# A change to a kernel

A Trainium2 kernel in raw Bass. Each change is traced through the code before it is run; then its result is given, and at the end why.

## The inputs

From the reference program:

~~~python
D_MODEL = 1024
BATCH = 1
SEQ = 512
DEPTH = 2
CTX_LEN = 256
GRID_W = 64
HEAD_DIM = 64
GLA_HEADS = 4
GLA_DK = 32
GLA_DV = 64
GLA_RANK = 16
GLA_TAU = 16.0
GLA_CHUNK = 64
NAT_HEADS = 4
NAT_WIN_ROWS = 8
NAT_WIN_COLS = 16
SWA_Q_HEADS = 8
SWA_KV_HEADS = 2
SWA_WINDOW = 128
SWA_BLOCK = SWA_WINDOW
ROPE_BASE = 10000.0
N_EXPERTS = 16
EXPERT_FF = 1024
CAPACITY_FACTOR = 2
NORM_EPS = 1e-6
GLA_WIDTH = GLA_HEADS * GLA_DV
NAT_WIDTH = NAT_HEADS * HEAD_DIM
SWA_WIDTH = SWA_Q_HEADS * HEAD_DIM
MIX_WIDTH = GLA_WIDTH + NAT_WIDTH + SWA_WIDTH
KV_WIDTHS = (GLA_HEADS * GLA_DK, GLA_WIDTH, GLA_RANK, GLA_RANK, NAT_WIDTH, NAT_WIDTH, SWA_KV_HEADS * HEAD_DIM, SWA_KV_HEADS * HEAD_DIM)
Q_WIDTHS = (GLA_HEADS * GLA_DK, GLA_WIDTH, NAT_WIDTH, SWA_WIDTH)
KV_WIDTH = sum(KV_WIDTHS)
IN_WIDTH = KV_WIDTH + sum(Q_WIDTHS)
kernel_name = 'hybrid_dit_gla_natten_swa_ecmoe'
_drawn_inputs = setup_inputs
def setup_inputs(seed: int = 0) -> dict:
    key = jax.random.key(seed)
    ks = jax.random.split(key, 18)
    def nrm(k, shape, scale):
        return jax.random.normal(k, shape, jnp.float32) * scale
    return {
        'x': nrm(ks[0], (BATCH, SEQ, D_MODEL), 1.0),
        'c': nrm(ks[1], (BATCH, D_MODEL), 1.0),
        'ctx': nrm(ks[2], (BATCH, CTX_LEN, D_MODEL), 1.0),
        'c_ctx': nrm(ks[3], (D_MODEL,), 1.0),
        'w_mod': nrm(ks[4], (DEPTH, D_MODEL, 6 * D_MODEL), 0.5 * D_MODEL ** -0.5),
        'b_mod': nrm(ks[5], (DEPTH, 6 * D_MODEL), 0.02),
        'norm_gains': 1.0 + nrm(ks[6], (DEPTH, 4, D_MODEL), 0.05),
        'w_in': nrm(ks[7], (DEPTH, D_MODEL, IN_WIDTH), D_MODEL ** -0.5),
        'w_out': nrm(ks[8], (DEPTH, MIX_WIDTH, D_MODEL), MIX_WIDTH ** -0.5),
        'gla_a_up': nrm(ks[9], (DEPTH, 2, GLA_RANK, GLA_HEADS * GLA_DK), GLA_RANK ** -0.5),
        'gla_a_bias': 1.0 + nrm(ks[10], (DEPTH, 2, GLA_HEADS * GLA_DK), 0.5),
        'gla_norm': 1.0 + nrm(ks[11], (DEPTH, GLA_DV), 0.05),
        'nat_rpb': nrm(ks[12], (DEPTH, NAT_HEADS, 2 * NAT_WIN_ROWS - 1, 2 * NAT_WIN_COLS - 1), 0.02),
        'swa_sink': nrm(ks[13], (DEPTH, SWA_Q_HEADS), 0.5),
        'w_router': nrm(ks[14], (DEPTH, D_MODEL, N_EXPERTS), D_MODEL ** -0.5),
        'w_gate': nrm(ks[15], (DEPTH, N_EXPERTS, D_MODEL, EXPERT_FF), D_MODEL ** -0.5),
        'w_up': nrm(ks[16], (DEPTH, N_EXPERTS, D_MODEL, EXPERT_FF), D_MODEL ** -0.5),
        'w_down': nrm(ks[17], (DEPTH, N_EXPERTS, EXPERT_FF, D_MODEL), EXPERT_FF ** -0.5),
    }
def setup_inputs(seed=0):
    import zlib
    import numpy as np
    out = dict(_drawn_inputs(seed))
    spreads = {}
    factors = {'nat_rpb': 8.0, 'swa_sink': 8.0}
    for name, (base, spread) in spreads.items():
        noise = np.random.default_rng([zlib.crc32(name.encode()), seed]).standard_normal(out[name].shape)
        drawn = base * np.exp(spread * noise) if base else spread * noise
        out[name] = __import__('jax').numpy.asarray(drawn.astype(out[name].dtype))
    for name, factor in factors.items():
        out[name] = (out[name] * factor).astype(out[name].dtype)
    return out
~~~

## The kernel

This version passes the check below. Parts that the changes do not touch are left out, as marked.

~~~python
import concourse.bass as bass
from concourse import mybir
from contextlib import ExitStack
P = 128
D = 1024
KC = D // P
LAT, CTX = 512, 256
TOK = LAT + CTX
NLT, NCT = LAT // P, CTX // P
NT = NLT + NCT
DEPTH = 2
GRID_W = 64
NAT_H, SWA_H, GLA_H = 4, 8, 4
NAT_ROWS, NAT_COLS = 8, 16
WINDOW = 128
HD = 64
DK, DV = 32, 64
TAU = 16.0
NE = 16
# ... lines 20 to 22 left out
NEG = -1e30
SCALE = HD ** -0.5
UNIT = 4096
RING = 4
MOD_UNITS, IN_UNITS, OUT_UNITS, FFN_UNITS = 12, 5, 2, 6 * NE
CW = CAP_L + CAP_C
SLOTS = 6
MOD_EARLY = 4
# ... lines 31 to 36 left out
MOD_SLOT = {1 + j * 7 // 4: MOD_EARLY + j for j in range(2 * MOD_UNITS - MOD_EARLY)}
# ... lines 38 to 40 left out
GK, GQ, NQ, NK, SK, SQ, AL = 0, 1, 2, 4, 6, 7, 11
NFM = 12
TM_GV, TM_NV, TM_SV, TM_GG = 0, 256, 512, 640
TMW = TM_GG + 256
C_ID, C_MF, C_MB, C_COS, C_SIN, C_ROT, C_HM, C_IOTA, C_SUM = 0, 128, 256, 384, 896, 1408, 1536, 1540, 1544
CONSTS = C_SUM + NE
P_BMOD, P_GAIN, P_AUP, P_AB, P_GG, P_SINK = 0, 96, 128, 256, 258, 322
PARAMS = P_SINK + SWA_H
UPT = NAT_H + SWA_H
PER = {"z": 2, "z_out": 2, "softplus": 2, "scan": 12, "totc": 2, "ke_arg": 2, "ke_exp": 2, "ke": 2,
       "tot_exp": 1, "keT": 3, "keT_out": 1, "dSm": 10, "dS": 5, "state": 10, "rope": 5, "rot": 5,
       "q_arg": 6, "q_exp": 6, "qk": 6, "gla_ms": 1, "gla_rms": 1, "gate_silu": 1, "gate_gain": 1,
# ... lines 53 to 60 stand in the diff
          "h_ctx": (KC, KC, KC, 0),
          "diag": (2, 2, 1, 1),
          "grow": (2, 2, 1, 1),
          "grow_out": (1, 1, 1, 1),
# ... lines 65 to 69 left out
def before(name, l, half):
    return sum(PASSES[name][:2 * l + (half == "f")])
def bass_hybrid_dit(nc, x_all, cvec, consts, band_d, iotarow_d, params_d, nat_bias, wstream, xkeep, pick_d, out):
# ... lines 73 to 76 left out
    AX = mybir.AxisListType.X
    V, S, T = nc.vector, nc.scalar, nc.tensor
    ctx = ExitStack()
    with ctx:
        def sb(name, n, dt=f32):
            return ctx.enter_context(nc.sbuf_tensor(name, [P, n], dt))
# ... lines 83 to 86 left out
        prm = sb("prm", DEPTH * PARAMS)
# ... lines 88 to 95 left out
        ps = ctx.enter_context(nc.psum_tensor("ps", [P, 8 * 512], f32))
        def bank(b, n=512, at=0):
            return ps[:, b * 512 + at:b * 512 + at + n]
        def v3(ap, a):
            return ap.rearrange("p (a b) -> p a b", a=a)
        ident = cst[:, C_ID:C_ID + P]
        X = v3(big[:, 0:NT * D], NT)
        GROW = v3(big[:, NT * D:NT * D + 2 * D], 2)
        XN = v3(big[:, 8 * D:8 * D + NT * D], NT)
        FM = v3(big[:, 0:NFM * TOK], NFM)
        TM = v3(big[:, NFM * TOK:], NT)
        hTv = v3(hT[:, :], KC)
# ... lines 108 to 116 left out
        def w(at, n):
            return work[:, at:at + n]
        CUM = [w(0, TOK), w(TOK, TOK)]
        E = [w((2 + i) * TOK, TOK) for i in range(6)]
        STATE = [v3(w(8 * TOK + d * NT * 256, NT * 256), NT) for d in range(2)]
        GX = 8 * TOK + 2 * NT * 256
        KET = v3(w(GX, 12 * P), 12)
        A_SB = w(GX, 512)
        A_TMP = w(GX + 512, 512)
        QBLK = [w(q, 512) for q in (0, 512, 1024, GX + 1024)]
        KW = 5 * P
        SC = [w(384 * i, 384) for i in range(2)]
# ... lines 129 to 135 stand in the diff
        CS = w(0, 16)
        CTMP = w(16, 16)
        CS32 = v3(sb("silu_c", KC * 32)[:, :], KC)
        nsink = sb("nsink", DEPTH * SWA_H)[:, :]
        masks = sb("masks", 4 * P, mybir.dt.bfloat16)
        band_lo, ident_lo = masks[:, 0:3 * P], masks[:, 3 * P:4 * P]
        AFM = sb("route_stats", 16)[:, :]
# ... lines 143 to 168 left out
        def sem(name):
            if name not in sems:
                sems[name] = ctx.enter_context(nc.semaphore(name))
            return sems[name]
# ... lines 173 to 193 left out
        def n_items(l, upto):
            return sum({1: NT + 4, 2: NT}[u] if u in (1, 2) else len(fm_items(l, u)) for u in range(upto))
        def units(l):
            out_ = []
            for ti, t in enumerate(tiles(l)):
                for kind, h in [("n", h) for h in range(NAT_H)] + [("s", h) for h in range(SWA_H)]:
                    out_.append((ti, t, kind, h))
            return out_
        def by_column(ap, packed):
            if packed:
                return ap.rearrange("p (c r) -> p c r", r=LAT // GRID_W)
            return ap.rearrange("p (r c) -> p c r", c=GRID_W)
        def local_keys(t):
            if t >= NLT:
                return 0, 0
            a, b = max(t - 1, 0), min(t + 2, NLT)
            return a * P, (b - a) * P
# ... lines 211 to 217 stand in the diff
        COMB_BANKS, LAST_BANKS = (7, 0, 1), (0, 1, 2)
        block = ctx.enter_context(nc.Block())
        @block.sync
        def _(sp):
# ... lines 222 to 261 left out
        def _(pool):
# ... lines 263 to 267 left out
            pool.tensor_copy(ident_lo, ident).then_inc(sem("band_lo"), 1)
            pool.dma_start(v3(prm[:, :], DEPTH), params_d.rearrange("l p c -> p l c")).then_inc(sem("param_in"), 16)
            pool.memset(router, 0.0).then_inc(sem("router_zero"), 1)
            pool.memset(ones[:, :], 1.0).then_inc(sem("ones_set"), 1)
            for l in range(DEPTH):
                us = units(l)
# ... lines 274 to 278 left out
                pool.wait_ge(sem("gate_silu"), 1 + l * PER["gate_silu"])
                pool.wait_ge(sem("param_in"), 16)
                g0, n = l * PARAMS + P_GG, width(l) // P
                gates = TM[:, 0:n, TM_GG:TMW].rearrange("p t (h v) -> p t h v", h=GLA_H)
# ... lines 283 to 296 stand in the diff
                for n, u in enumerate(stts):
                    if n >= 4:
# ... lines 299 to 305 stand in the diff
                for i, t in enumerate(tiles(l)):
                    pool.wait_ge(sem("x_mid"), i + 1 + l * PER["x_mid"])
                    pool.wait_ge(sem("xn"), i + 1 + before("xn", l, "f"))
# ... lines 309 to 345 left out
        def _(act):
# ... lines 347 to 349 left out
            S.activation(CTMP[:, 0:16], CS, ACT.Exp, scale=-1.0).then_inc(sem("c_exp"), 1)
            def square(x, junk, out_, done):
                chain(S.activation(junk, x, ACT.Square, scale=D ** -0.5, accum_out=out_))
                S.activation(out_, out_, ACT.Sqrt, bias=EPS).then_inc(sem(done), 1)
            def norm_square(l, half, i, t):
# ... lines 355 to 359 left out
                elif half == "f":
                    act.wait_ge(sem("x_mid"), i + 1 + l * PER["x_mid"])
                square(X[:, t, :], XN[:, t, :], ss[:, NT + t:NT + t + 1], "sq")
            def norm_scale(l, half, i, t):
                act.wait_ge(sem("rms"), i + 1 + before("rms", l, half))
                S.activation(XN[:, t, :], X[:, t, :], ACT.Copy, scale=rs[:, NT + t:NT + t + 1]).then_inc(sem("xn"), 1)
            def h_ctx(l, half):
                s = 0 if half == "a" else 1
                act.wait_ge(sem("cols"), 2 * (2 * l + s) + 2)
                for k in range(KC):
                    act.wait_ge(sem("xT"), 2 * k + 2 + before("xT", l, half))
                    S.activation(hTv[:, k, LAT:TOK], bank(2 * (k % 2) + 1, CTX), ACT.Identity, scale=colv[:, s, 1, 0, k:k + 1],
                                 bias=colv[:, s, 1, 1, k:k + 1]).then_inc(sem("h_ctx"), 1)
            def project_out(l, unit, parts):
                n = n_items(l, unit)
                for dst, b, k, shape in parts:
                    act.wait_ge(sem("proj"), n + 1 + l * PER["proj"])
                    S.activation(dst, shape(bank(n % 4, k)), ACT.Copy).then_inc(sem("proj_out"), 1)
# ... lines 378 to 389 left out
            def gla_exps(l):
                for d in range(2):
# ... lines 392 to 394 left out
                    S.activation(E[2 + d], E[2 + d], ACT.Ln, bias=1.0).then_inc(sem("softplus"), 1)
            def gla_keys(l):
                for d in range(2):
                    act.wait_ge(sem("ke_arg"), d + 1 + l * PER["ke_arg"])
                    S.activation(E[d], E[d], ACT.Exp).then_inc(sem("ke_exp"), 1)
                act.wait_ge(sem("totc"), 2 + l * PER["totc"])
                S.activation(grs[:, 0:12], gss[:, 0:12], ACT.Exp).then_inc(sem("tot_exp"), 1)
                act.wait_ge(sem("keT"), 3 + l * PER["keT"])
                S.activation(w(GX, 12 * P), ps[:, 4 * 512:4 * 512 + 12 * P], ACT.Copy).then_inc(sem("keT_out"), 1)
            def gla_queries(l, j):
                if j >= 0:
                    e = E[j][:, 0:width(l)]
                    act.wait_ge(sem("q_arg"), j + 1 + l * PER["q_arg"])
                    S.activation(e, e, ACT.Exp).then_inc(sem("q_exp"), 1)
            def gla_gate(l):
                act.wait_ge(sem("proj_out"), n_items(l, 3) + l * PER["proj_out"])
                n = width(l) // P
                S.activation(TM[:, 0:n, TM_GG:TMW], TM[:, 0:n, TM_GG:TMW], ACT.Silu).then_inc(sem("gate_silu"), 1)
            def gla_rms(l):
                n = width(l) // P
                act.wait_ge(sem("gla_ms"), 1 + l * PER["gla_ms"])
                S.activation(grs[:, 0:4 * n], gss[:, 0:4 * n], ACT.Sqrt, scale=1.0 / DV, bias=EPS).then_inc(sem("gla_rms"), 1)
            def modrow(n):
                act.wait_ge(sem("modrow"), n + 1)
                S.activation(MODROW, bank(7), ACT.Copy).then_inc(sem("modrow_out"), 1)
            def attend(l):
                us = units(l)
                nt = width(l) // P
# ... lines 423 to 457 stand in the diff
                n = 2 if ctx_too else 1
                S.activation(big[:, NT * D:NT * D + n * D], ps[:, 4 * 512:4 * 512 + n * D], ACT.Copy)\
                    .then_inc(sem("grow_out"), 1)
            def post(l, half):
                ts = tiles(l)
                nxt = (l, "f") if half == "a" else (l + 1, "a")
                for i in range(len(ts) + 2):
                    if i < len(ts):
                        if half == "a":
                            act.wait_ge(sem("wo"), i + 1 + l * PER["wo"])
                            src = ps[:, (i % 2) * D:(i % 2) * D + D]
# ... lines 469 to 477 left out
            def ffn(l):
# ... lines 479 to 485 left out
                S.activation(RPART[:, 0:LAT], bank(6), ACT.Copy).then_inc(sem("router_sb"), 1)
                act.wait_ge(sem("logit_sub"), 1 + l * PER["logit_sub"])
                S.activation(LOG[:, 0:nt, :], LOG[:, 0:nt, :], ACT.Exp).then_inc(sem("logit_exp"), 1)
# ... lines 489 to 497 left out
                def picked(i, g):
                    act.wait_ge(sem("gather"), i * (3 if ctx_too else 2) + (g + 1 + l * PER["gather"]))
                    for k in range(4):
                        last = S.activation(XST[:, 4 * g + k, :, 0:CAP_L], v3(bank((7, 0)[g], P, k * P), 2), ACT.Identity,
                                            scale=colv[:, 1, 0, 0, 4 * g + k:4 * g + k + 1],
                                            bias=colv[:, 1, 0, 1, 4 * g + k:4 * g + k + 1])
                    if g:
                        last.then_inc(sem("xs"), 1)
                def expert(i, e, last_pair):
# ... lines 507 to 513 left out
                    S.activation(HT.rearrange("p (h j) c -> p h j c", h=2)[:, :, :, 0:CAP_L],
                                 bank(5).rearrange("p (j h c) -> p h j c", j=4, h=2), ACT.Copy).then_inc(sem("ht"), 1)
                    if ctx_too:
                        act.wait_ge(sem("hidT_c"), i * 2 + (e + 1))
                        S.activation(HT.rearrange("p (h j) c -> p h j c", h=2)[:, :, :, CAP_L:CW],
                                     bank(6).rearrange("p (j z h c) -> p z h j c", j=4, z=2, h=2)[:, 1], ACT.Copy).then_inc(sem("ht_c"), 1)
# ... lines 520 to 541 left out
                act.wait_ge(sem("modrow"), k + 1)
# ... lines 543 to 554 left out
                        .then_inc(sem("proj_out"), 1)
# ... lines 556 to 559 left out
                    S.activation(TM[:, t, TM_GV:TM_GV + m], bank(n % 4, m), ACT.Copy).then_inc(sem("proj_out"), 1)
# ... lines 561 to 563 left out
                    S.activation(TM[:, 2 * j:2 * j + 2, TM_NV:TM_SV], v3(bank(n % 4), 2), ACT.Copy).then_inc(sem("proj_out"), 1)
# ... lines 565 to 574 left out
                    S.activation(TM[:, t, TM_SV:TM_SV + m], bank(n % 4, m), ACT.Copy).then_inc(sem("proj_out"), 1)
# ... lines 576 to 588 left out
        def _(dve):
            link = Chain(dve, "dve_chain")
# ... lines 591 to 593 left out
            dve.wait_ge(sem("band_lo"), 1)
# ... lines 595 to 604 left out
            def mod_out(n0, n1):
                l, a, n = n0 // MOD_UNITS, 8 * (n0 % MOD_UNITS), 8 * (n1 - n0)
                dve.wait_ge(sem("param_in"), 16)
                dve.wait_ge(sem("modcol"), n1)
                V.tensor_tensor(modc[:, l * 96 + a:l * 96 + a + n], bank(6, n, 384 + a),
                                prm[:, l * PARAMS + P_BMOD + a:l * PARAMS + P_BMOD + a + n], ALU.add).then_inc(sem("mod_out"), 1)
                dve.wait_ge(sem("mod_out"), (MOD_EARLY, MOD_UNITS, 2 * MOD_UNITS).index(n1) + 1)
# ... lines 612 to 626 left out
            def gla_decay(l):
                p0 = l * PARAMS
                for d in range(2):
                    dve.wait_ge(sem("z"), d + 1 + l * PER["z"])
                    bias = prm[:, p0 + P_AB + d:p0 + P_AB + d + 1]
# ... lines 632 to 653 left out
                dve.wait_ge(sem("proj_out"), 2 + l * PER["proj_out"])
# ... lines 655 to 673 left out
            def rope(l):
                for i, b in enumerate([SK, SQ, SQ + 1, SQ + 2, SQ + 3]):
# ... lines 676 to 678 left out
                    V.tensor_tensor(FM[:, b, 0:LAT], FM[:, b, 0:LAT], A_TMP, ALU.add).then_inc(sem("rope"), 1)
                    dve.wait_ge(sem("rope"), i + 1 + l * PER["rope"])
            def gla_queries(l):
# ... lines 682 to 696 left out
                for d in range(2):
                    for i in range(3):
                        dve.wait_ge(sem("q_exp"), 3 * d + i + 1 + l * PER["q_exp"])
                        src = FM[:, GK, 0:n] if i == 1 else q
                        V.scalar_tensor_tensor(E[3 * d + i][:, 0:n], E[3 * d + i][:, 0:n], 1.0 if i == 1 else DK ** -0.5,
                                               src, ALU.mult, ALU.mult).then_inc(sem("qk"), 1)
                dve.wait_ge(sem("qk"), 6 + l * PER["qk"])
            def gla_out(l):
                hmb = cst[:, C_HM:C_HM + GLA_H].unsqueeze(2).broadcast_to([P, GLA_H, P])
                ts = tiles(l)
                def queries(i):
                    c = slice(ts[i] * P, (ts[i] + 1) * P)
                    for d in range(2):
                        V.tensor_tensor(v3(QBLK[2 * (i % 2) + d], GLA_H), E[3 * d][:, c].unsqueeze(1).broadcast_to([P, GLA_H, P]), hmb,
                                        ALU.mult).then_inc(sem("qblk"), 1)
# ... lines 712 to 715 left out
                for i in range(len(ts)):
                    if i + 1 < len(ts):
                        if i:
                            dve.wait_ge(sem("scores"), i + l * PER["scores"])
                        queries(i + 1)
                    dve.wait_ge(sem("scores"), i + 1 + l * PER["scores"])
# ... lines 722 to 726 left out
                    V.tensor_tensor(A_SB, A_SB, A_TMP, ALU.add).then_inc(sem("A"), 1)
# ... lines 728 to 732 left out
                link(V.tensor_tensor(sq, glao[:, 0:n], glao[:, 0:n], ALU.mult))
                V.reduce_sum(gss[:, 0:4 * nt], v3(sq, 4 * nt), AX).then_inc(sem("gla_ms"), 1)
                dve.wait_ge(sem("gla_rms"), 1 + l * PER["gla_rms"])
                link(V.reciprocal(grs[:, 0:4 * nt], grs[:, 0:4 * nt]))
                link(V.tensor_tensor(v3(glao[:, 0:n], 4 * nt), v3(glao[:, 0:n], 4 * nt),
                                     grs[:, 0:4 * nt].unsqueeze(2).broadcast_to([P, 4 * nt, DV]), ALU.mult))
                dve.wait_ge(sem("gate_gain"), 1 + l * PER["gate_gain"])
                V.tensor_tensor(v3(glao[:, 0:n], nt), v3(glao[:, 0:n], nt), TM[:, 0:nt, TM_GG:TMW], ALU.mult)\
                    .then_inc(sem("gla_o"), 1)
                dve.wait_ge(sem("gla_o"), 1 + l * PER["gla_o"])
# ... lines 743 to 804 stand in the diff
                    V.tensor_tensor(v3(DIAG[wch], KC), ident.unsqueeze(1).broadcast_to([P, KC, P]),
                                    gcol[:, 8 * wch:8 * wch + 8].unsqueeze(2).broadcast_to([P, KC, P]), ALU.mult)\
                        .then_inc(sem("diag"), 1)
            def post(l, half):
# ... lines 809 to 812 left out
                for i, t in enumerate(tiles(l)):
# ... lines 814 to 816 left out
                    link(V.reciprocal(rs[:, t:t + 1], ss[:, t:t + 1]))
                    src = ps[:, (i % 2) * D:(i % 2) * D + D] if half == "a" else ACC[:, t, :]
                    V.scalar_tensor_tensor(GAIN_X, src, rs[:, t:t + 1], GROW[:, 0 if t < NLT else 1, :], ALU.mult, ALU.mult)\
# ... lines 820 to 827 left out
                    V.tensor_tensor(X[:, t, :], X[:, t, :], GAIN_X, ALU.add).then_inc(sem(done), 1)
# ... lines 829 to 833 left out
            def route(l):
# ... lines 835 to 838 left out
                st = AFM
# ... lines 840 to 853 left out
                for r in range(CAP_L // 8):
                    sl = slice(8 * r, 8 * r + 8)
                    src, dst = a[r % 2], a[(r + 1) % 2]
# ... lines 857 to 860 left out
            def ffn(l):
# ... lines 862 to 889 left out
                def add(i):
# ... lines 891 to 953 left out
        def _(pe):
# ... lines 955 to 957 left out
            def mod_rows(n, ob):
                at = mod_at(n)
                u = v3(arrived(at), KC)
                for kc in range(KC):
                    j = kc % 4
                    last = T.matmul(ob[32 * j:32 * j + 32, :], CS32[:, kc, :], u[:, kc, :], start=kc < 4, stop=kc >= 4)
                last.then_inc(sem("modrow"), 1)
                pe.drain().then_inc(ring_used[lap(at)[0]], 1)
# ... lines 966 to 993 left out
                        pe.wait_ge(sem("proj_out"), n - 3 + l * PER["proj_out"])
# ... lines 995 to 1034 left out
            def gla_z(l):
                pe.wait_ge(sem("proj_out"), n_items(l, 1) + l * PER["proj_out"])
                aup = prm[:, l * PARAMS + P_AUP:l * PARAMS + P_AUP + P]
                for d in range(2):
                    r = slice(32 * d, 32 * d + 16)
                    T.matmul(bank(4 + d), aup[r, :], FM[r, AL, 0:LAT], start=True, stop=True)
                    T.matmul(bank(6 + d, CTX), aup[r, :], FM[r, AL, LAT:TOK], start=True, stop=True).then_inc(sem("z"), 1)
# ... lines 1042 to 1056 left out
            def rot(l, i):
                if i < 5:
                    b = [SK, SQ, SQ + 1, SQ + 2, SQ + 3][i]
                    if i == 0:
                        pe.wait_ge(sem("proj_out"), n_items(l, 4) + l * PER["proj_out"])
                    if i >= 2:
                        pe.wait_ge(sem("rope"), i - 1 + l * PER["rope"])
                    T.matmul(bank(6 + i % 2), cst[:, C_ROT:C_ROT + P], FM[:, b, 0:LAT], start=True, stop=True).then_inc(sem("rot"), 1)
            def gla_out(l):
                pe.wait_ge(sem("qk"), 6 + l * PER["qk"])
                pe.wait_ge(sem("proj_out"), n_items(l, 5) + l * PER["proj_out"])
                pe.wait_ge(sem("rope"), 5 + l * PER["rope"])
                ts = tiles(l)
                def scores(i):
                    pe.wait_ge(sem("qblk"), 2 * i + 2 + l * PER["qblk"])
                    if i >= 2:
                        pe.wait_ge(sem("A"), i - 1 + l * PER["A"])
                    for d in range(2):
                        last = T.matmul(bank((4, 0)[i % 2] + d), E[3 * d + 1][:, ts[i] * P:(ts[i] + 1) * P], QBLK[2 * (i % 2) + d],
                                        start=True, stop=True)
                    last.then_inc(sem("scores"), 1)
                scores(0)
                for i, t in enumerate(ts):
# ... lines 1080 to 1087 left out
                    for h in range(GLA_H):
                        last = T.matmul(bank(6 + i % 2, DV, h * DV), A_SB[:, h * P:(h + 1) * P], TM[:, t, TM_GV + h * DV:TM_GV + (h + 1) * DV],
                                        start=False, stop=h == GLA_H - 1)
                    last.then_inc(sem("o"), 1)
            def attend(l):
                us = units(l)
                nt = width(l) // P
                pe.wait_ge(sem("gla_o"), (l + 1) * PER["gla_o"])
                for k in range(2):
                    for t in range(nt):
# ... lines 1098 to 1169 stand in the diff
                    pe.wait_ge(sem("diag"), wch + 1 + before("diag", l, half))
                    for j in range(2):
                        last = T.matmul(bank(4 + 2 * wch + j), ones[:, :], DIAG[wch][:, j * 512:(j + 1) * 512], start=True, stop=True)
                    last.then_inc(sem("grow"), 1)
            def w_out(l):
                u = [v3(arrived(OUT_AT[l] + j), KC) for j in range(2)]
                for i, t in enumerate(tiles(l)):
                    if i >= 2:
                        pe.wait_ge(sem("y_used"), i - 1 + before("y_used", l, "a"))
                    for j in range(2):
                        for kc in range(KC):
                            last = T.matmul(bank(2 * (i % 2) + j), hTv[:, kc, t * P:(t + 1) * P], u[j][:, kc, :], start=kc == 0, stop=kc == KC - 1)
                    last.then_inc(sem("wo"), 1)
# ... lines 1183 to 1200 left out
            def ffn(l):
# ... lines 1202 to 1217 left out
                def combine(i, cs, wait_hid=None, banks=COMB_BANKS):
                    for c in cs:
# ... lines 1220 to 1222 left out
                        elif c == 1 and wait_hid is not None:
# ... lines 1224 to 1366 left out
def _layout(np, a):
# ... lines 1368 to 1379 left out
    for l in range(DEPTH):
        for k in range(MOD_UNITS):
            stream[mod_at(l * MOD_UNITS + k)] = rows(a["w_mod"][l][:, 512 * k:512 * (k + 1)]).reshape(P, UNIT)
        gk, gv, gaf, gab, nk, nv, sk, sv, gq, gg, nq, sq = (a["w_in"][l][:, at[i]:at[i + 1]] for i in range(12))
# ... lines 1384 to 1392 left out
        for j in range(2):
            wo = np.concatenate([a["w_out"][l][0:512], a["w_out"][l][512:][sq_order]], 0)
# ... lines 1395 to 1414 left out
    bias = np.full((DEPTH, NLT, NAT_H, P, 3 * P), NEG, f)
    for j in range(NLT):
        k0, k1 = max(j - 1, 0) * P, min(j + 2, NLT) * P
# ... lines 1418 to 1440 left out
~~~

## The check

Each version is built for the chip and then run in the instruction-level simulator with its race detector on. The run must end, and the outputs must be finite and agree with the reference within bounds. A version can fail by a data race, a semaphore race, a deadlock, NaN or inf, wrong values, a read of memory that it has not written, or a refusal by the build. The simulator fills memory that was never written with NaN and refuses most reads of bytes that still belong to an earlier tile. The race detector takes semaphore waits and drains, with what follows from them, as order. Queue order serves between TensorE's matmuls and transposes, except in the row-tile case below; on another engine it does not order a compute instruction's write after an earlier compute instruction's read, whatever the distance. It also counts as data races, when nothing orders them, two engines on one PSUM bank and 32-partition quadrant, reads included; two matmuls from different row tiles of one tiling mode into one bank and quadrant; and two Pool instructions in which different Q7 cores both read or both write the same 16 partitions, the cores being counted from each operand's start partition. A wait on an engine's compute instruction covers its earlier compute instructions. Most reads of SBUF or PSUM bytes last written under another tensor's name are refused, padding included.

## Change 1, to the kernel above

~~~diff
--- before.py
+++ after.py
@@ -53,8 +53,8 @@
        "gla_o": 1, "router_in": 1, "router_parts": 1, "router_sb": 1,
        "logits": 1, "logit_sub": 1, "logit_exp": 1, "aff": 1, "affT": 1, "picked": 1, "iota": 16,
        "proj": 2 * NT + 28, "proj_out": 2 * NT + 28, "qblk": 2 * NT, "scores": NT, "A": NT, "o": NT, "o_out": NT,
-       "s": UPT * NT, "max": UPT * NT, "exp": UPT * NT, "diagr": UPT * NT, "T": UPT * NT, "pt_out": UPT * NT,
-       "pv": UPT * NT // 2, "mix": UPT * NT // 2, "bias": 16 * NAT_H * NLT // 4, "wo": NT, "x_mid": NT,
+       "s": UPT * NT // 2, "max": UPT * NT, "exp": UPT * NT, "den": UPT * NT // 2, "recip": UPT * NT // 2, "T": UPT * NT,
+       "pt_even": UPT * NT // 2, "pt_odd": UPT * NT // 2, "pv": UPT * NT // 2, "mix": UPT * NT // 2, "bias": 16 * NAT_H * NLT // 4, "wo": NT, "x_mid": NT,
        "acc_zero": NT, "gather": 3 * PAIRS, "comb": PAIRS * 2 * NT, "acc": PAIRS * 2 * NT}
 PASSES = {"xT": (2 * KC, 2 * KC, 2 * KC, KC),
           "h_t": (KC, KC, KC, KC),
@@ -129,7 +129,8 @@
         PR = [w(768 + KW * i, KW) for i in range(2)]
         PT = [w(2048 + KW * i, KW) for i in range(4)]
         BIAS = [w(4608 + 384 * i, 384) for i in range(4)]
-        RDIAG = [w(6144 + P * i, P) for i in range(2)]
+        RBC = [w(6144 + P * i, P) for i in range(2)]
+        RWIDE = [w(7168 + P * i, P) for i in range(2)]
         AST = w(6400, 96)
         MODROW = w(6656, 512)
         BAND = w(4096, 3 * P)
@@ -211,7 +212,11 @@
         def score_place(u, nl):
             at_ = (2 * (u % 2) + 1) * 512
             return ps[:, at_ - nl:at_], ps[:, at_:at_ + CTX], ps[:, at_ - nl:at_ + CTX]
-        KEY_COPY = [(NK, GK), (NK + 1, GQ), (SK, AL)]
+        def pairs(l):
+            return len(units(l)) // 2
+        def stats(p):
+            at_ = 6400 + 16 * (p % 4)
+            return {n: w(at_ + 2 * i, 2) for i, n in enumerate(("both", "local", "neg", "local_sum", "sum", "sink", "den"))}
         F_ORD, B_ORD = [4, 5, 0, 1, 2, 3], [5, 4, 3, 2, 1, 0]
         def acc_total(l):
             return (l * NT + len(tiles(l))) * 2 * PAIRS
@@ -283,14 +288,6 @@
                 pool.tensor_tensor(gates, gates, prm[:, g0:g0 + DV].unsqueeze(1).unsqueeze(1).broadcast_to([P, n, GLA_H, DV]), ALU.mult)\
                     .then_inc(sem("gate_gain"), 1)
                 pool.wait_ge(sem("gate_gain"), 1 + l * PER["gate_gain"])
-                pool.wait_ge(sem("qk"), (l + 1) * PER["qk"])
-                pool.wait_ge(sem("rope"), (l + 1) * PER["rope"])
-                pool.wait_ge(sem("proj_out"), n_items(l, 5) + l * PER["proj_out"])
-                for i, (b, other) in enumerate(KEY_COPY):
-                    pool.tensor_copy(FM[64:P, other, :], FM[64:P, b, :]).then_inc(sem("key_copy"), 1)
-                    pool.memset(FM[0:64, other, :], 0.0).then_inc(sem("keys"), 1)
-                    pool.wait_ge(sem("key_copy"), 3 * l + i + 1)
-                    pool.memset(FM[64:P, b, :], 0.0).then_inc(sem("keys"), 1)
                 n = 0
                 pool.wait_ge(sem("gla_o"), 1 + l * PER["gla_o"])
                 stts = [u for u, x in enumerate(us) if x[2] == "n" and x[1] < NLT]
@@ -299,7 +296,7 @@
                         pool.wait_ge(sem("max"), stts[n - 4] + 1 + l * PER["max"])
                     nl = local_keys(us[u][1])[1]
                     pool.dma_start(BIAS[n % 4][:, 0:nl], nat_bias[l, us[u][1], us[u][3], :, 0:nl]).then_inc(sem(f"bias{n % 4}"), 16)
-                pool.wait_ge(sem("pv"), len(us) // 2 + l * PER["pv"])
+                pool.wait_ge(sem("pv"), pairs(l) + l * PER["pv"])
                 for t in tiles(l):
                     src = x_all if l == 0 else xkeep
                     pool.dma_start(X[:, t, :], src[t * P:(t + 1) * P, :]).then_inc(sem(f"x_back{t}"), 16)
@@ -423,35 +420,36 @@
                 act.wait_ge(sem("glaT"), l + 1)
                 S.activation(hTv[:, 0:2, 0:nt * P], v3(ps[:, 4 * 512:4 * 512 + 2 * TOK], 2)[:, :, 0:nt * P], ACT.Copy)\
                     .then_inc(sem("glaT_out"), 1)
-                for u in range(len(us) + 2):
-                    if u < len(us):
-                        ti, t, kind, h = us[u]
-                        k0, nl = local_keys(t)
-                        act.wait_ge(sem("max"), u + 1 + l * PER["max"])
-                        if u >= 2:
-                            act.wait_ge(sem("T"), u - 1 + l * PER["T"])
-                        st = AST[:, 8 * (u % 4):8 * (u % 4) + 8]
-                        local, context, both = score_place(u, nl)
+                for p in range(pairs(l) + 2):
+                    if p < pairs(l):
+                        st = stats(p)
+                        for j in range(2):
+                            u = 2 * p + j
+                            t, kind = us[u][1:3]
+                            nl = local_keys(t)[1]
+                            act.wait_ge(sem("max"), u + 1 + l * PER["max"])
+                            if p:
+                                act.wait_ge(sem("T"), u - 1 + l * PER["T"])
+                            local, context, both = score_place(u, nl)
+                            neg = st["neg"][:, j:j + 1]
+                            if kind == "s":
+                                last = S.activation(PR[j][:, 0:nl + CTX], both, ACT.Exp, bias=neg, scale=SCALE, accum_out=st["sum"][:, j:j + 1])
+                            else:
+                                if nl:
+                                    S.activation(PR[j][:, 0:nl], SC[j][:, 0:nl], ACT.Exp, bias=neg, accum_out=st["local_sum"][:, j:j + 1])
+                                last = S.activation(PR[j][:, nl:nl + CTX], context, ACT.Exp, bias=neg, scale=SCALE, accum_out=st["sum"][:, j:j + 1])
+                            last.then_inc(sem("exp"), 1)
                         if kind == "s":
-                            context = both
-                        elif nl:
-                            S.activation(PR[u % 2][:, 0:nl], SC[u % 2][:, 0:nl], ACT.Exp, bias=st[:, 2:3], accum_out=st[:, 4:5])
-                        if kind == "s":
-                            orig = h // 2 + 4 * (h % 2)
-                            S.activation(st[:, 6:7], prm[:, l * PARAMS + P_SINK + orig:l * PARAMS + P_SINK + orig + 1], ACT.Exp,
-                                         bias=st[:, 2:3])
-                        first = 0 if kind == "s" else nl
-                        S.activation(PR[u % 2][:, first:nl + CTX], context, ACT.Exp, bias=st[:, 2:3],
-                                     scale=SCALE, accum_out=st[:, 5:6]).then_inc(sem("exp"), 1)
-                    v = u - 1
-                    if 0 <= v < len(us):
+                            S.activation(st["sink"], st["sink"], ACT.Exp).then_inc(sem("den"), 1)
+                    if l == 0 and p - 2 in MOD_SLOT:
+                        modrow(MOD_SLOT[p - 2])
+                    if p < pairs(l):
+                        v = 2 * p + 1
                         n = local_keys(us[v][1])[1] + CTX
                         act.wait_ge(sem("T"), v + 1 + l * PER["T"])
-                        if v >= 4:
-                            act.wait_ge(sem("pv"), v // 2 - 1 + l * PER["pv"])
-                        S.activation(PT[v % 4][:, 0:n], ps[:, 4 * 512:4 * 512 + n], ACT.Copy).then_inc(sem("pt_out"), 1)
-                        if l == 0 and v % 2 == 0 and v // 2 - 1 in MOD_SLOT:
-                            modrow(MOD_SLOT[v // 2 - 1])
+                        if p >= 2:
+                            act.wait_ge(sem("pv"), p - 1 + l * PER["pv"])
+                        S.activation(PT[v % 4][:, 0:n], ps[:, 4 * 512:4 * 512 + n], ACT.Copy).then_inc(sem("pt_odd"), 1)
             def gate_rows(l, half):
                 ctx_too = l < DEPTH - 1
                 act.wait_ge(sem("grow"), (2 if ctx_too else 1) + before("grow", l, half))
@@ -743,62 +741,72 @@
             def attend(l):
                 us = units(l)
                 nb = 0
-                for u in range(len(us) + 3):
-                    if u < len(us):
-                        ti, t, kind, h = us[u]
-                        k0, nl = local_keys(t)
-                        dve.wait_ge(sem("s"), u + 1 + l * PER["s"])
-                        if u >= 2:
-                            dve.wait_ge(sem("exp"), u - 1 + l * PER["exp"])
-                        st = AST[:, 8 * (u % 4):8 * (u % 4) + 8]
-                        local, context, both = score_place(u, nl)
+                def mix(p):
+                    dve.wait_ge(sem("pv"), p + 1 + l * PER["pv"])
+                    if l == 0 and MOD_SLOT.get(p) == MOD_UNITS:
+                        mod_out(MOD_EARLY, MOD_UNITS)
+                    t, kind, h = us[2 * p][1:]
+                    o, r = bank(6, P), RBC[p % 2]
+                    link(V.tensor_copy(r, bank(6, P, P)))
+                    if kind == "n" and t < NLT:
+                        dst = by_column(hTv[:, 2 + h // 2, 0:LAT], False)[:, 16 * t:16 * (t + 1), :]
+                        V.tensor_tensor(dst, by_column(o, True), by_column(r, True), ALU.mult).then_inc(sem("mix"), 1)
+                    else:
+                        k = 2 + h // 2 if kind == "n" else 4 + h // 2
+                        V.tensor_tensor(hTv[:, k, t * P:(t + 1) * P], o, r, ALU.mult).then_inc(sem("mix"), 1)
+                for p in range(pairs(l) + 2):
+                    if p < pairs(l):
+                        st = stats(p)
+                        dve.wait_ge(sem("s"), p + 1 + l * PER["s"])
+                        for j in range(2):
+                            u = 2 * p + j
+                            t, kind, h = us[u][1:]
+                            nl = local_keys(t)[1]
+                            local, context, both = score_place(u, nl)
+                            m, ml, neg = st["both"][:, j:j + 1], st["local"][:, j:j + 1], st["neg"][:, j:j + 1]
+                            if kind == "s":
+                                orig = h // 2 + 4 * (h % 2)
+                                link(V.reduce_max(m, both, AX))
+                                last = V.tensor_scalar(neg, m, -SCALE, nsink[:, l * SWA_H + orig:l * SWA_H + orig + 1], ALU.mult, ALU.min)
+                                if j:
+                                    link(last)
+                                    sinks = prm[:, l * PARAMS + P_SINK:l * PARAMS + P_SINK + SWA_H].rearrange("p (z g) -> p g z", z=2)[:, h // 2, :]
+                                    last = V.tensor_tensor(st["sink"], sinks, st["neg"], ALU.add)
+                            elif nl:
+                                dve.wait_ge(sem(f"bias{nb % 4}"), 16 * (nb // 4 + 1) + l * PER["bias"])
+                                V.reduce_max(m, context, AX)
+                                link(V.scalar_tensor_tensor(SC[j][:, 0:nl], local, SCALE, BIAS[nb % 4][:, 0:nl], ALU.mult, ALU.add))
+                                link(V.reduce_max(ml, SC[j][:, 0:nl], AX))
+                                link(V.tensor_scalar(ml, m, SCALE, ml, ALU.mult, ALU.max))
+                                last = V.tensor_scalar(neg, ml, -1.0, None, ALU.mult)
+                                nb += 1
+                            else:
+                                link(V.reduce_max(m, context, AX))
+                                last = V.tensor_scalar(neg, m, -SCALE, None, ALU.mult)
+                            last.then_inc(sem("max"), 1)
+                    if p >= 2:
+                        mix(p - 2)
+                    if p < pairs(l):
+                        v = 2 * p
+                        t, kind = us[v][1:3]
+                        nl = local_keys(t)[1]
+                        dve.wait_ge(sem("T"), v + 1 + l * PER["T"])
+                        V.tensor_copy(PT[v % 4][:, 0:nl + CTX], ps[:, 4 * 512:4 * 512 + nl + CTX]).then_inc(sem("pt_even"), 1)
                         if kind == "s":
-                            orig = h // 2 + 4 * (h % 2)
-                            link(V.reduce_max(st[:, 1:2], both, AX))
-                            V.tensor_scalar(st[:, 2:3], st[:, 1:2], -SCALE, nsink[:, l * SWA_H + orig:l * SWA_H + orig + 1],
-                                            ALU.mult, ALU.min).then_inc(sem("max"), 1)
-                        elif nl:
-                            dve.wait_ge(sem(f"bias{nb % 4}"), 16 * (nb // 4 + 1) + l * PER["bias"])
-                            V.reduce_max(st[:, 1:2], context, AX)
-                            link(V.scalar_tensor_tensor(SC[u % 2][:, 0:nl], local, SCALE, BIAS[nb % 4][:, 0:nl], ALU.mult, ALU.add))
-                            link(V.reduce_max(st[:, 0:1], SC[u % 2][:, 0:nl], AX))
-                            link(V.tensor_scalar(st[:, 3:4], st[:, 1:2], SCALE, st[:, 0:1], ALU.mult, ALU.max))
-                            V.tensor_scalar(st[:, 2:3], st[:, 3:4], -1.0, None, ALU.mult).then_inc(sem("max"), 1)
-                            nb += 1
+                            dve.wait_ge(sem("den"), p + 1 - NAT_H // 2 * (us[v][0] + 1) + l * PER["den"])
+                            link(V.tensor_tensor(st["den"], st["sum"], st["sink"], ALU.add))
+                            den = st["den"]
                         else:
-                            link(V.reduce_max(st[:, 1:2], context, AX))
-                            V.tensor_scalar(st[:, 2:3], st[:, 1:2], -SCALE, None, ALU.mult).then_inc(sem("max"), 1)
-                    v = u - 1
-                    if 0 <= v < len(us):
-                        ti, t, kind, h = us[v]
-                        dve.wait_ge(sem("exp"), v + 1 + l * PER["exp"])
-                        if v >= 2:
-                            dve.wait_ge(sem("T"), v - 1 + l * PER["T"])
-                        st = AST[:, 8 * (v % 4):8 * (v % 4) + 8]
-                        terms = [5] + ([6] if kind == "s" else [4] if t < NLT else [])
-                        den = st[:, 5:6]
-                        if len(terms) == 2:
-                            den = st[:, 7:8]
-                            link(V.tensor_tensor(den, st[:, terms[0]:terms[0] + 1], st[:, terms[1]:terms[1] + 1], ALU.add))
-                        link(V.reciprocal(st[:, 3:4], den))
-                        V.tensor_scalar(RDIAG[v % 2], ident, st[:, 3:4], None, ALU.mult).then_inc(sem("diagr"), 1)
-                    v = u - 3
-                    if v >= 0 and v % 2:
-                        ti, t, kind, h = us[v]
-                        dve.wait_ge(sem("pv"), v // 2 + 1 + l * PER["pv"])
-                        if l == 0 and MOD_SLOT.get(v // 2) == MOD_UNITS:
-                            mod_out(MOD_EARLY, MOD_UNITS)
-                        o = bank(6, P)
-                        if kind == "n" and t < NLT:
-                            dst = by_column(hTv[:, 2 + h // 2, 0:LAT], False)[:, 16 * t:16 * (t + 1), :]
-                            V.tensor_copy(dst, by_column(o, True)).then_inc(sem("mix"), 1)
-                        else:
-                            k = 2 + h // 2 if kind == "n" else 4 + h // 2
-                            V.tensor_copy(hTv[:, k, t * P:(t + 1) * P], o).then_inc(sem("mix"), 1)
+                            dve.wait_ge(sem("exp"), v + 2 + l * PER["exp"])
+                            den = st["sum"]
+                            if nl:
+                                link(V.tensor_tensor(st["den"], st["sum"], st["local_sum"], ALU.add))
+                                den = st["den"]
+                        V.reciprocal(v3(RWIDE[p % 2], 2), den.unsqueeze(2).broadcast_to([P, 2, HD])).then_inc(sem("recip"), 1)
             def gate_rows(l, half):
                 s = 0 if half == "a" else 1
                 if half == "a":
-                    dve.wait_ge(sem("pv"), len(units(l)) // 2 + l * PER["pv"])
+                    dve.wait_ge(sem("pv"), pairs(l) + l * PER["pv"])
                 for wch in range(2 if l < DEPTH - 1 else 1):
                     g0 = l * PARAMS + P_GAIN + 16 * s + 8
                     link(V.tensor_tensor(gcol[:, 8 * wch:8 * wch + 8], modv[:, l, 24 * s + 16:24 * s + 24, wch], prm[:, g0:g0 + KC], ALU.mult))
@@ -1098,72 +1106,72 @@
                         last = T.transpose(ps[:, 4 * 512 + k * TOK + t * P:4 * 512 + k * TOK + (t + 1) * P],
                                            glao[:, t * 256 + k * P:t * 256 + (k + 1) * P], ident)
                 last.then_inc(sem("glaT"), 1)
-                pe.wait_ge(sem("keys"), 6 * (l + 1))
                 pe.wait_ge(sem("band_lo"), 1)
-                def scores(u):
-                    ti, t, kind, h = us[u]
+                def scores(p):
+                    t, kind, h = us[2 * p][1:]
                     k0, nl = local_keys(t)
                     qb, kb = (NQ + h // 2, NK + h // 2) if kind == "n" else (SQ + h // 2, SK)
-                    if h % 2:
-                        kb = dict(KEY_COPY)[kb]
-                    q = FM[:, qb, t * P:(t + 1) * P]
-                    if u >= 2:
-                        pe.wait_ge(sem("exp"), u - 1 + l * PER["exp"])
-                    local, context, both = score_place(u, nl)
+                    head = [slice(HD * j, HD * j + HD) for j in range(2)]
+                    place = [score_place(2 * p + j, nl) for j in range(2)]
+                    if p:
+                        pe.wait_ge(sem("exp"), 2 * p + l * PER["exp"])
                     if nl:
-                        T.matmul(local, q, FM[:, kb, k0:k0 + nl], start=True, stop=kind == "n")
+                        for j in range(2):
+                            T.matmul(place[j][0], FM[head[j], qb, t * P:(t + 1) * P], FM[head[j], kb, k0:k0 + nl], start=True, stop=kind == "n")
+                    for j in range(2):
+                        last = T.matmul(place[j][1], FM[head[j], qb, t * P:(t + 1) * P], FM[head[j], kb, LAT:TOK], start=True, stop=True)
                     if nl and kind == "s":
                         off = P if t == 0 else 0
-                        T.matmul(local, ident_lo, band_lo[:, off:off + nl], start=False, stop=True)
-                    T.matmul(context, q, FM[:, kb, LAT:TOK], start=True, stop=True).then_inc(sem("s"), 1)
-                def products(u):
-                    if u == 0:
+                        for j in range(2):
+                            last = T.matmul(place[j][0], ident_lo, band_lo[:, off:off + nl], start=False, stop=True)
+                    last.then_inc(sem("s"), 1)
+                def turn(u):
+                    pe.wait_ge(sem("exp"), u + 1 + l * PER["exp"])
+                    if u % 2:
+                        pe.wait_ge(sem("pt_even"), u // 2 + 1 + l * PER["pt_even"])
+                    elif u:
+                        pe.wait_ge(sem("pt_odd"), u // 2 + l * PER["pt_odd"])
+                    else:
                         pe.wait_ge(sem("glaT_out"), l + 1)
-                    pe.wait_ge(sem("pt_out"), u + 2 + l * PER["pt_out"])
-                    if u >= 2:
-                        pe.wait_ge(sem("mix"), u // 2 + l * PER["mix"])
-                    n = MOD_SLOT.get(u // 2, 0)
+                    for j in range((local_keys(us[u][1])[1] + CTX) // P):
+                        last = T.transpose(ps[:, 4 * 512 + j * P:4 * 512 + (j + 1) * P], PR[u % 2][:, j * P:(j + 1) * P], ident)
+                    last.then_inc(sem("T"), 1)
+                def products(p):
+                    pe.wait_ge(sem("pt_odd"), p + 1 + l * PER["pt_odd"])
+                    if p:
+                        pe.wait_ge(sem("mix"), p + l * PER["mix"])
+                    n = MOD_SLOT.get(p, 0)
                     if l == 0 and n > MOD_EARLY:
                         mod_cols(n - 1, MODROW)
-                    t = us[u][1]
+                    t = us[2 * p][1]
                     k0, nl = local_keys(t)
                     kt = [k0 // P + j for j in range(nl // P)] + [NLT, NLT + 1]
                     for j, tk in enumerate(kt):
-                        for v in (u, u + 1):
-                            kind, h = us[v][2:]
+                        for i in range(2):
+                            kind, h = us[2 * p + i][2:]
                             c = TM_NV + h * HD if kind == "n" else TM_SV + (h % 2) * HD
-                            r_ = 64 * (v % 2)
-                            last = T.matmul(bank(6, P)[r_:r_ + 64, :], TM[:, tk, c:c + HD], PT[v % 4][:, j * P:(j + 1) * P],
-                                            start=j == 0, stop=j == len(kt) - 1)
-                    last.then_inc(sem("pv"), 1)
-                scores(0)
-                for u in range(len(us) + 3):
-                    if u + 1 < len(us):
-                        scores(u + 1)
-                    v = u - 1
-                    if 0 <= v < len(us):
-                        nk = (local_keys(us[v][1])[1] + CTX) // P
-                        pe.wait_ge(sem("diagr"), v + 1 + l * PER["diagr"])
-                        if v == 0:
-                            pe.wait_ge(sem("glaT_out"), l + 1)
-                        if v >= 1:
-                            pe.wait_ge(sem("pt_out"), v + l * PER["pt_out"])
-                        for j in range(nk):
-                            last = T.matmul(ps[:, 4 * 512 + j * P:4 * 512 + (j + 1) * P], PR[v % 2][:, j * P:(j + 1) * P], RDIAG[v % 2],
-                                            start=True, stop=True)
-                        last.then_inc(sem("T"), 1)
-                    v = u - 3
-                    if v >= 0 and v % 2 == 0:
-                        products(v)
-                        if l == 0 and v // 2 in MOD_SLOT:
-                            mod_rows(MOD_SLOT[v // 2], bank(7))
+                            T.matmul(bank(6, P)[HD * i:HD * i + HD, :], TM[:, tk, c:c + HD], PT[(2 * p + i) % 4][:, j * P:(j + 1) * P],
+                                     start=j == 0, stop=j == len(kt) - 1)
+                    pe.wait_ge(sem("recip"), p + 1 + l * PER["recip"])
+                    T.transpose(bank(6, P, P), RWIDE[p % 2], ident).then_inc(sem("pv"), 1)
+                for p in range(pairs(l) + 2):
+                    if 1 <= p <= pairs(l):
+                        turn(2 * p - 2)
+                    if p < pairs(l):
+                        scores(p)
+                    if 1 <= p <= pairs(l):
+                        turn(2 * p - 1)
+                    if p >= 2:
+                        products(p - 2)
+                        if l == 0 and p - 2 in MOD_SLOT:
+                            mod_rows(MOD_SLOT[p - 2], bank(7))
                 if l == 0:
-                    pe.wait_ge(sem("mix"), len(us) // 2)
+                    pe.wait_ge(sem("mix"), pairs(l))
                     mod_cols(2 * MOD_UNITS - 1, MODROW)
             def gate_rows(l, half):
                 n = 2 if l < DEPTH - 1 else 1
                 if half == "a":
-                    pe.wait_ge(sem("mix"), len(units(l)) // 2 + l * PER["mix"])
+                    pe.wait_ge(sem("mix"), pairs(l) + l * PER["mix"])
                     if l == 0:
                         pe.wait_ge(sem("mod_out"), 3)
                 for wch in range(n):
~~~

### Trace

1. Hunks in order.
- PER: "s" halved, "diagr" and "pt_out" gone; "den", "recip", "pt_even" and "pt_odd" added.
- Buffers: RDIAG goes; RBC at work 6144..6400, RWIDE at 7168..7424.
- KEY_COPY goes; `pairs` and `stats` are added, with four slots of 16 columns at 6400.
- Pool: key copies and memsets go, and so do the waits on qk, rope and proj_out; the pv wait is respelled.
- ACT attend: works by pairs and increments exp, den and pt_odd.
- DVE attend: works by pairs, with max, pt_even, recip and mix; reciprocals go to RWIDE, and RBC scales the output.
- PE attend: K=64 score matmuls per head, plain transposes (`turn`), products plus a transpose into bank 6 columns 128..255, and increments of s, T and pv.
- The gate_rows waits are respelled.

2. Buffers. SC ends at 768, PR at 2048, PT at 4608 and BIAS at 6144. RBC follows, stats take 6400..6464, MODROW 6656..7168 and RWIDE 7168..7424. `GX` is 9216 and KET runs to 10752, so RWIDE lies inside work. RWIDE and RBC cover STATE[0], whose users end before `gla_o`, and DVE writes them after that. The last stats field, den, takes columns 12..13 of 16. No overlap.

3. Are the keys ready without Pool? PE's gla_out waits `qk` 6, `proj_out` for n_items(l, 5) and `rope` 5, all before attend on the same queue. The zeroed halves are no longer read: head 0 uses partitions 0..63 and head 1 uses 64..127 of both q and k. For SWA, h even is kv head 0 and h odd is kv head 1, as `orig` says. Pool's bias DMA still waits `gla_o`, and the X reload still waits on all of pv, which PE raises after every FM and TM read. The removal leaves no gap.

4. Row tiles. Head 0 (row tile 0) writes banks 0 and 1; head 1 (row tile 64) writes banks 2 and 3, by `(2 * (u % 2) + 1) * 512`. The two row tiles never share a bank. The mask matmul has K=128, another tiling mode, and adds to the open local group; the context group lies in the next bank, so its start does not clear the local bits. As the Trainium skill's PSUM page puts it, a first matmul clears the flags of its own bank and written quadrants only. Legal.

5. Bank 6. Products take 64-partition halves in columns 0..127. The transpose of RWIDE follows in columns 128..255, once the groups have ended. RWIDE holds 64 copies of each head's reciprocal, so the transpose yields head 0 on partitions 0..63 and head 1 on 64..127, matching `o`. mod_cols data sits from column 384. Bit clearing does not remove data. In `mix`, `link(V.tensor_copy(r, bank(6, P, P)))` moves one operand to SBUF, so the multiply has a single PSUM input, as the PSUM page requires. PE's next products waits mix p.

6. Reuse distances.
- SC at pair p: DVE waits s p+1, raised after PE waited exp 2p, so ACT's reads of pair p-1 are over.
- PR[j]: ACT waits T u-1, which covers turn(u-2).
- PT even: mix(p-2) has waited pv p-1 before the DVE copy. PT odd: ACT waits pv p-1.
- RWIDE[p%2]: the same pv wait covers its reader. RBC: chain waits lie between.
- Banks 4 and 5: odd turns wait pt_even, even turns wait pt_odd, and turn(0) waits glaT_out.

All ordered.

7. Statistics. For SWA, j=0 writes neg column 0; j=1 links its reduce and its tensor_scalar, then adds both sinks to both negs. The max increment for the odd unit is on that add. ACT's `S.activation(st["sink"], ...)` comes after the wait for it. The rearrangement `(z g) -> g z` gives sinks g and 4+g, the right two. DVE reads sum and sink after den, which comes after both exps on ACT. For NATTEN it waits exp v+2. Values look right.

8. Does the pipeline turn over in layer 0? At p=0: scores(0), s 1, max 1 and 2, exp 1 and 2. DVE waits T 1; PE iteration 1 gives turn(0), pt_even 1, then scores(1) (exp 2 met), turn(1), T 2, pt_odd 1. At p=2, turn(2) needs pt_odd 1, and products(0) needs pt_odd 1 and recip 1, both met. mix(0) in DVE iteration 2 gets pv 1. ACT's modrow(n) at p waits on PE iteration p, which needs nothing later from ACT. The last trip, p=pairs+1, has only products and mix. It turns over.

9. Counts against PER, from `units`: per tile 4 NATTEN and 8 SWA units, so 2 NATTEN pairs and 4 SWA pairs. Layer 0 has 6 tiles, 36 pairs.
- s: 36 against 12*6//2 = 36.
- pt_even, pt_odd, recip and pv: 36 each. max, exp and T: 72 each.
- den: ACT increments only under `if kind == "s":`, so 4*6 = 24. PER["den"] is `UPT * NT // 2` = 36. These disagree.

10. Is the disagreement harmless? The wait is `p + 1 - NAT_H // 2 * (us[v][0] + 1) + l * PER["den"]`. In layer 0, p=2, ti=0 gives 3-2 = 1, met by the first den. Middle: p=8, ti=1 gives 9-4 = 5, the fifth SWA pair. Last: p=35, ti=5 gives 36-12 = 24, equal to the total. So the local expression counts SWA pairs only, and the layer offset should match 24. In layer 1, p=2, ti=0 waits for 1+36 = 37.

11. Can den reach 37 there? It enters layer 1 at 24. ACT raises it to 25 at pair 2. For another den ACT must pass pair 3, whose exp waits max 7 of the layer. DVE issues max for pair 3 only in its iteration 3, after the wait of iteration 2. PE can finish turn(5), since pt_even for pair 2 was raised before the den wait, but scores and turns for later pairs give no max. Den stays at 25 and DVE waits for ever. The name den is new in this diff, so no unseen line of the passing code raises it. Layer 1 does run attend: DEPTH is 2 and every engine indexes it by l.

12. Weighing. The layer 0 accesses examined close. The den offset of 36 against 24 increments stops DVE at the first SWA pair of layer 1 on every schedule, and ACT and PE then wait behind it. The forecast is a hang in the second layer, with no earlier fault found in the printed lines.

Verdict before the run: it deadlocks (chance of passing: 3 in 100).

### Result

The version deadlocked.

~~~text
DeadlockException: Deadlock detected!
simulate(): machine quiescent with 17 timeline(s) still parked — deadlock:
  core 0 I-1448: parked on SemWait { wait: SyncWait { sync_type: semaphore, id: 136, ant_name: Some("max"), wait_mode: sem_ge_imm, wait_value: Some(79), wait_reg: None }, receive_overhead_ns: 4 }
  core 0 I-194: parked on SemWait { wait: SyncWait { sync_type: semaphore, id: 104, ant_name: Some("ring_used0"), wait_mode: sem_ge_imm, wait_value: Some(10), wait_reg: None }, receive_overhead_ns: 0 }
  core 0 I-3591: parked on SemWait { wait: SyncWait { sync_type: semaphore, id: 193, ant_name: Some("den"), wait_mode: sem_ge_imm, wait_value: Some(37), wait_reg: None }, receive_overhead_ns: 7 }
[cut]
~~~

## Trying a fix

Steps 9 to 11 found this. The `den` wait of 37 is layer 1's first, 1 + `PER["den"]` of 36, against 24 increments from layer 0. The `max` wait of 79 is 72 + 7, ACT at pair 3. The entry must count SWA pairs only: `SWA_H * NT // 2`, 24.

~~~diff
--- before.py
+++ after.py
@@ -54,5 +54,5 @@
        "logits": 1, "logit_sub": 1, "logit_exp": 1, "aff": 1, "affT": 1, "picked": 1, "iota": 16,
        "proj": 2 * NT + 28, "proj_out": 2 * NT + 28, "qblk": 2 * NT, "scores": NT, "A": NT, "o": NT, "o_out": NT,
-       "s": UPT * NT // 2, "max": UPT * NT, "exp": UPT * NT, "den": UPT * NT // 2, "recip": UPT * NT // 2, "T": UPT * NT,
+       "s": UPT * NT // 2, "max": UPT * NT, "exp": UPT * NT, "den": SWA_H * NT // 2, "recip": UPT * NT // 2, "T": UPT * NT,
        "pt_even": UPT * NT // 2, "pt_odd": UPT * NT // 2, "pv": UPT * NT // 2, "mix": UPT * NT // 2, "bias": 16 * NAT_H * NLT // 4, "wo": NT, "x_mid": NT,
        "acc_zero": NT, "gather": 3 * PAIRS, "comb": PAIRS * 2 * NT, "acc": PAIRS * 2 * NT}
~~~

Layer 0 ends with `den` at 24, so the first SWA pair of layer 1 waits for 25, which ACT raises after that pair's `exp`. The last pair, 23 with tile index 3, waits for 24 - 8 + 24 = 40, equal to 24 + 16 increments. The other new counts match 36 or 72. The main risk is a race or a wrong value in layer 1 or later that the hang hid; the buffer reuse there follows the same distances as layer 0. Chance of passing: 88 in 100.

The patched version passed the check.

The run confirms that layer 1 now passes its `den` waits and that both layers end, with the outputs in bounds and no race reported; the patched version was not run on a chip. The patch cures the fault. It changes one count, adds no wait and gives up nothing of the pairing or the overlap. The same offset could be mended in DVE's wait instead, by writing `l * SWA_H * NT // 2` there.

## Why change 1 failed

The rule comes from the code: a per-layer offset must equal the increments actually issued in the earlier layer.

Before the change, the sink's exponential came ahead of the activation that raised `exp`. That semaphore rose once for every unit of either kind, so `UPT * NT` was its true total, and no semaphore in these lines counted one kind against an offset for both.

A chip would hang too, because the semaphore never reaches the value; the Trainium skill's page on debugging hangs lists unsatisfiable semaphore waits as a cause.

The trace in hindsight. The forecast of a hang in the second layer was right, and steps 9 to 11 decided it. The patched version changes only the offset, so its pass supports, in the simulator, what steps 4 to 6 concluded on the head-split row tiles, bank 6 and the buffer reuse. It settles nothing about the chip. The trace named no second fault, and the run showed none.

To carry over. When a new semaphore is raised only for some kinds of work, count its increments over a whole layer and compare them with the per-layer offset. Then evaluate the first wait of the second layer, because the first layer multiplies a wrong offset by zero.
